# A change to a kernel

A Trainium2 kernel in raw Bass. Each change is traced through the code before it is run; then its result is given, and at the end why.

## The inputs

From the reference program:

~~~python
D_MODEL = 1024
BATCH = 1
SEQ = 512
DEPTH = 1
PLE_DIM = 256
MIX_WIDTH = D_MODEL
ATTN_WIDTH = MIX_WIDTH // 2
CONV_WIDTH = MIX_WIDTH - ATTN_WIDTH
V_DIM = 64
NOPE_DIM = 64
ROPE_DIM = 32
N_ATTN_HEADS = ATTN_WIDTH // V_DIM
Q_RANK = D_MODEL // 4
KV_RANK = D_MODEL // 4
N_CONV_GROUPS = 8
CONV_K = 3
IN_COLS = Q_RANK + KV_RANK + ROPE_DIM + 3 * CONV_WIDTH
D_FF = ((8 * D_MODEL // 3 + 255) // 256) * 256
ROPE_THETA = 10000.0
Q_BLOCK = 128
EPS = 1e-6
DEPTH_2 = 2
CHUNK = 64
N_MIXERS = 2
RET_HEADS = 4
RET_DK = D_MODEL // RET_HEADS
RET_DV = 2 * RET_DK
RET_QK = RET_HEADS * RET_DK
RET_VW = RET_HEADS * RET_DV
ROPE_BASE = 10000.0
ATT_HEADS = 16
ATT_DH = D_MODEL // ATT_HEADS
PAST_CHUNKS = 8
BAND_PAST = PAST_CHUNKS * CHUNK
BAND = (PAST_CHUNKS + 1) * CHUNK
MAX_REL = 256
REL_TABLE = MAX_REL + CHUNK
D_FF_2 = 4 * D_MODEL
_drawn_inputs = setup_inputs
def setup_inputs(seed=0):
    out = dict(first_inputs(seed))
    for name, value in second_inputs(seed + 1).items():
        if name != "x":
            out[name + "_2"] = value
    return out
def setup_inputs(seed=0):
    import zlib
    import numpy as np
    out = dict(_drawn_inputs(seed))
    spreads = {}
    factors = {'ple_norm': 3.065,
     'mix_norm_g_2': 4.024,
     'ret_gn_g_2': 8.0,
     'att_rel_bias_2': 8.0,
     'mlp_norm_g_2': 3.259}
    for name, (base, spread) in spreads.items():
        noise = np.random.default_rng([zlib.crc32(name.encode()), seed]).standard_normal(out[name].shape)
        drawn = base * np.exp(spread * noise) if base else spread * noise
        out[name] = __import__('jax').numpy.asarray(drawn.astype(out[name].dtype))
    for name, factor in factors.items():
        out[name] = (out[name] * factor).astype(out[name].dtype)
    return out
~~~

## The kernel

This version passes the check below. Parts that the changes do not touch are left out, as marked.

~~~python
from contextlib import ExitStack
import concourse.bass as bass
from concourse import mybir
F32 = mybir.dt.float32
F32R = mybir.dt.float32r
I32 = mybir.dt.int32
ALU = mybir.AluOpType
ACT = mybir.ActivationFunctionType
P = 128
S = 512
D = 1024
KD = D // P
CH = 2048
EPS = 1e-6
MASKED = -3.0e38
# ... lines 16 to 37 left out
MLP_GROUPS = 4
# ... lines 39 to 48 left out
    def __init__(self, prev, groups, iters=1):
        self.chunks, self.groups, self.iters = len(groups), sum(groups), iters
        self.upto = [sum(groups[:j]) for j in range(len(groups) + 1)]
        self.prev = prev
        self.chunk0, self.raw0, self.group0, self.pair0 = prev.end() if prev else (0, 0, 0, (0, 0))
        self.odd = self.group0 % 2
        self.pair = tuple((self.groups + (p == self.odd)) // 2 for p in (0, 1))
        assert iters == 1 or self.chunks % 2 == 0
        assert self.raw0 % 2 == self.chunk0 % 2
# ... lines 58 to 65 left out
    def chunk(self, j, i=0):
        return Chunk(self, j, i)
    def group(self, pos, i=0):
        return Group(self, pos, i)
class Chunk:
    def __init__(self, ph, j, i):
        self.slot = (ph.chunk0 + j) % 2
        self.number = ph.chunk0 + j + i * ph.chunks
        self.loads = ((ph.raw0 + j) // 2 + 1) * 16 + i * (ph.chunks // 2 * 16)
        self.early = isinstance(self.number, int) and self.number < 2
        first = isinstance(i, int) and i == 0 and j < 2 and ph.prev is not None
        self.raw_free = ph.prev.raw_free(j) if first else self.number - 1
        if j >= 2:
            self.two_before = ph.group0 + i * ph.groups + ph.upto[j - 1]
        elif j == 1 and not self.early:
            self.two_before = ph.group0 + i * ph.groups
        elif not self.early:
            self.two_before = ph.group0 - ph.prev.last_groups()
class Group:
    def __init__(self, ph, pos, i):
        self.pair = (pos + ph.odd) % 2
        self.done = ph.group0 + pos + 1 + i * ph.groups
        self.empty = (ph.pair0[self.pair] + pos // 2) * 2 + i * (2 * ph.pair[self.pair])
        self.virgin = isinstance(self.empty, int) and self.empty == 0
# ... lines 90 to 93 left out
class Mlp:
    BLOCKS, LOADS, UPS, TAKEN, PARTS = 11, 7, 4, 9, 12
    A11, A12, S3, M, A21, S1, S4 = range(4, 11)
    AT_ONCE = (S1, S4)
    Q1, Q7, Q6, Q2, Q4, Q5, Q3 = 1, 2, 3, 4, 5, 6, 8
    def __init__(self, prev, layer):
        self.prev, self.layer, self.first = prev, layer, MLP_GROUPS * layer
        self.chunk0, self.raw0, self.group0, self.pair0 = prev.end()
# ... lines 102 to 108 left out
    def ready(self, g, b, half):
        return self.chunk0 + 2 * (self.BLOCKS * g + b) + half + 1
    def done(self, g, b, half):
        return self.group0 + 2 * (self.BLOCKS * g + b) + half + 1
    def released(self, g, b, half):
# ... lines 114 to 118 left out
        before = divmod(n - 2, self.BLOCKS)
# ... lines 120 to 132 left out
    def taken(self, g, product):
        return (self.first + g) * self.TAKEN + product
    def part(self, g, n):
        return (self.first + g) * self.PARTS + n
    def sums(self, g, n):
        return (self.first + g) * 8 + n
# ... lines 139 to 153 left out
FFN_LAST = Phase(FFN, [1] * 10)
GATE = Phase(FFN_LAST, [1] * 4)
RET = Phase(GATE, [1, 1, 1, 1, 1, 1, 2, 2], RH)
MLP_A = Mlp(RET, 0)
ATT_ORDER = [(kind, g) for kind, g in zip("qkvqkvqkvqkvoooo", (0, 0, 0, 1, 1, 1, 2, 2, 2, 3, 3, 3, 0, 1, 2, 3))]
ATT = Phase(MLP_A, [4 if kind == "o" else 1 for kind, _ in ATT_ORDER])
# ... lines 160 to 166 left out
def pair_at(quarter):
    return divmod(quarter - ATT_FIRST, ATT_EVERY) if quarter >= ATT_FIRST else (-1, -1)
# ... lines 169 to 178 stand in the diff
N_MIX = Norm(None, 8, 8)
N_Q = Norm(N_MIX, 2, 2)
N_KV = Norm(N_Q, 2, 2)
N_CONVG = Norm(N_KV, 4, 4)
N_ATTG = Norm(N_CONVG, 4, 4)
N_POST = Norm(N_ATTG, 8, 0)
N_FFN = Norm(N_POST, 8, 8)
N_PLE = Norm(N_FFN, 8, 0, halves=True)
# ... lines 187 to 196 stand in the diff
 conv_ur conv_tap conv conv_out0 conv_out1 conv_read conv_inv att_weighed w_part kv_hi q_rope qr_hi qr_lo q_nope_hi r_squared ext_built mask_set
 pair_s pair_mx pair_nmx pair_exp pair_rs pair_p pair_t pair_hi pair_lo pair_pv pair_shift pair_o
 post_x o_zero ffn_hi ffn_lo ple_x ple_xhi ple_xlo ple_n ple_e
# ... lines 200 to 208 stand in the diff
        def sb(name, shape, dt=F32):
            return ctx.enter_context(nc.sbuf_tensor(name, shape, dt))
        s = {name: ctx.enter_context(nc.semaphore(name)) for name in SEMAPHORES}
        raw_ready = [s["raw_ready0"], s["raw_ready1"]]
# ... lines 213 to 217 left out
        hn_hi = sb("hn_hi", [P, KD, S], F32R)
        hn_lo = sb("hn_lo", [P, KD, S], F32R)
# ... lines 220 to 225 left out
        raw = sb("raw", [P, 2, CH])
# ... lines 227 to 230 left out
        tab = sb("tab", [P, 2, S])
        aux_at = nc.sbuf_base
        aux = sb("aux", [P, 4, S])
        ident = sb("ident", [P, P])
        ones_r = sb("ones_r", [P, P], F32R)
        ones = ones_r[:, :].bitcast(F32)
# ... lines 237 to 244 left out
        small = sb("small", [P, 5, 8])
        gain_pair = sb("gain_pair", [P, 2])
        rstd = sb("rstd", [P, S])
        ps = ctx.enter_context(nc.psum_tensor("ps", [P, 8, S], F32))
        ssq, sq, tmp, r_bc = scr[:, 0, :], scr[:, 1:3, :], scr[:, 3:5, :], scr[:, 5, :]
        sflat = scr[:, :, :].rearrange("p a b -> p (a b)")
        mx, nmx, sm, rs, r_col = (small[:, n, :] for n in range(5))
# ... lines 252 to 287 left out
        FFN_SPLIT = 2
# ... lines 289 to 291 left out
        GATE_SPLIT = 4
        GATE_ORDER = tuple(range(GATE_SPLIT, KD)) + tuple(range(GATE_SPLIT))
        gate_e_hi, gate_e_lo = hid_lo[:, 8:12, :], hid_lo[:, 12:16, :]
# ... lines 295 to 315 left out
        class Pair:
            scale = 1.0
            def __init__(self, p):
                self.p = self.nth = p
# ... lines 320 to 357 left out
        class TwoPair(Pair):
            negated = (7, 8)
            def __init__(self, p):
                self.p, self.group, self.half = p, p // 2, p % 2
                self.nth = ONE_PAIRS + p
                self.slot = 8 * (self.group % 2)
                self.other = ATT.group(ATT.upto[1 + (ATT_FIRST + ATT_EVERY * p) // 4])
                self.merged = p < ATT_PAIRS - 1
# ... lines 366 to 394 left out
        x_tok = o_buf[:, :, :].rearrange("p (t h) s -> p t (h s)", t=4)
        u_squared = x
# ... lines 397 to 413 left out
        def part_of(what, n):
# ... lines 415 to 418 left out
            if what == "b":
                return u_squared[:, 2 * n:2 * n + 2, 0:256], [ap[:, B21, rows, :] for ap in hid_blocks]
            return sum_of(what, n), [ap[:, T_AT[what], rows, :] for ap in hid_blocks]
        def sum_of(what, n):
# ... lines 423 to 428 stand in the diff
        def ret_score(j):
# ... lines 430 to 434 left out
        def _(sp):
# ... lines 436 to 473 left out
            sp.wait_ge(s["conv_out0"], 2)
            sp.wait_ge(s["conv_out1"], 2)
            sp.dma_start(aux[:, 2:4, :].rearrange("p a (b c) -> p (a b) c", b=2),
                         T["p"][0, 0].rearrange("(t p) c -> p t c", p=P)).then_inc(s["rows_in"], 16)
            for m in range(2, 4):
                load(WOUT.chunk(m), w_out[m], KD)
# ... lines 480 to 486 stand in the diff
                for j in range(pairs):
                    load(ph.chunk(2 * j, i), w_gate[g * 4 + j], KD)
                    load(ph.chunk(2 * j + 1, i), w_up[g * 4 + j], KD)
            down = T["w_down"][0, 0:2048, :].rearrange("(g k p) (m c) -> g m p k c", p=P, k=8, c=256)
# ... lines 491 to 515 left out
            def load_mlp(ml, aux_free, last):
# ... lines 517 to 522 left out
                for g in range(MLP_GROUPS):
# ... lines 524 to 529 left out
                    for half in range(2):
                        sp.dma_start(a21[:, half, :].rearrange("p (k c) -> p k c", k=2),
                                     w2[g, 0, 1, :, 2 * half:2 * half + 2, :]).then_inc(s["a21_in"], 16)
                    if g == 0:
                        sp.wait_ge(*aux_free)
                    else:
                        sp.wait_ge(s["w_lo_ready"], ml.ready(g - 1, ml.S4, 1))
# ... lines 537 to 543 stand in the diff
                    load_raw(g, 5, w2[g, 1, 0], 4)
                    load_raw(g, 6, w2[g, 1, 1], 4)
                    if g + 1 < MLP_GROUPS:
# ... lines 547 to 576 left out
        def _(pool):
# ... lines 578 to 632 left out
            before = (FFN_LAST.chunk0 + 6 - first) // 2
# ... lines 634 to 674 left out
        def _(pe):
# ... lines 676 to 691 left out
            def product(c, g, kt, cols, m0, act_hi, act_lo, act_wait=None, ks=None, start=True, stop=True):
                hi = w_hi[:, c.slot, 0:kt * cols].rearrange("p (k c) -> p k c", k=kt)
                lo = w_lo[:, c.slot, 0:kt * cols].rearrange("p (k c) -> p k c", k=kt)
                ks = ks or range(kt)
                if start:
                    group_empty(g)
                for k in ks:
                    if act_wait is not None:
                        act_wait(k)
                    for m in range(2):
                        at = slice((m0 + m) * P, (m0 + m) * P + P)
                        ins = three(ps[:, g.bank(m), :], hi[:, k, at], lo[:, k, at],
                                    act_hi[:, k, :], act_lo[:, k, :], start and k == ks[0], stop and k == ks[-1])
                if stop:
                    ins.then_inc(s["group_done"], 1)
                return ins
# ... lines 708 to 714 left out
            def stat_halves(norm, half, halves=sq_halves):
                pe.wait_ge(s["norm_acc"], norm.acc0 + norm.n + half)
                if half == 0:
                    pe.wait_ge(s["norm_ln"], norm.index)
                ins = pe.matmul(ps[:, 7, :], ones_r[:, :], halves[:, half, :],
                                start=half == 0, stop=half == 1, skip_group_check=True)
                if half:
                    ins.then_inc(s["norm_stat"], 1)
            def stat_columns(norm):
                pe.wait_ge(s["norm_acc"], norm.acc0 + norm.n - 1)
                for t in range(4):
                    ins = pe.matmul(ps[:, 6, t:t + 1], ssq[:, t * P:(t + 1) * P], ones[:, 0:1], start=True, stop=True)
                ins.then_inc(s["col_stat"], 1)
# ... lines 728 to 812 left out
            def pair_scores(a, tiles):
                p = a.p
                for t in tiles:
# ... lines 816 to 818 left out
                        pe.wait_ge(a.sem("mx"), 8 * a.nth + 2)
# ... lines 820 to 825 left out
                    last = len(parts[0]) - 1
# ... lines 827 to 837 left out
                pe.wait_ge(a.sem("mx"), 8 * a.nth + 2)
# ... lines 839 to 936 left out
            def ffn_new(k):
                pe.wait_ge(s["norm_lo"], N_FFN.out0 + FFN_ORDER.index(k) + 1)
# ... lines 939 to 941 left out
                    stat(N_FFN)
# ... lines 943 to 949 stand in the diff
                    for m in range(2):
                        at = slice(m * P, m * P + P)
                        ins = three(ps[:, 4 + m, :], hi[:, k, at], lo[:, k, at], ffn_e_hi[:, k, :], ffn_e_lo[:, k, :],
                                    k == 0, k == FFN_SPLIT - 1)
                ins.then_inc(s["apart_done"], 1)
# ... lines 955 to 982 left out
            def gate_product(m, ks, wait, start=True, stop=True):
                return product(GATE.chunk(m), GATE.group(m), KD, 256, 0, hn_hi, hn_lo, wait, ks, start, stop)
            def gate_new(k):
# ... lines 986 to 994 stand in the diff
                pe.wait_ge(s["gate_e_lo"], k + 1)
                for m in range(2):
                    at = slice(m * P, m * P + P)
                    ins = three(ps[:, 4 + m, :], hi[:, k, at], lo[:, k, at], gate_e_hi[:, k, :], gate_e_lo[:, k, :],
                                k == 0, k == GATE_SPLIT - 1)
            ins.then_inc(s["apart_done"], 1)
# ... lines 1001 to 1095 left out
                    pe.wait_ge(s["mlp_up_taken"], ml.ups(g, m - 2))
# ... lines 1097 to 1148 left out
            def mlp(ml, norm, kept, between=None):
                def in_second(k):
                    if k >= 4:
                        to_tokens(kept, k - 4)
                    if 3 <= k < 5:
                        stat_halves(norm, k - 3)
                def in_third(k):
                    if k < 4:
                        to_tokens(kept, 4 + k)
                for g in range(MLP_GROUPS):
                    for m in range(4):
                        mlp_up(ml, g, m, normed(norm) if (g, m) == (0, 0) else None,
                               {(0, 1): in_second, (0, 2): in_third}.get((g, m)))
                    if g:
                        pe.wait_ge(s["mlp_taken"], ml.taken(g - 1, ml.Q2))
                    else:
                        pe.wait_ge(s["x_copied"], kept + KD)
                    for b, act_block, bank, opens in PRODUCTS:
                        if b == ml.A12:
                            pe.wait_ge(s["mlp_up_taken"], ml.ups(g, 3))
                        if b == ml.M:
                            pe.wait_ge(s["mlp_taken"], ml.taken(g, ml.Q1))
                        if b == ml.A21:
                            pe.wait_ge(s["mlp_taken"], ml.taken(g, ml.Q7))
                        if b == ml.S1:
                            pe.wait_ge(s["mlp_taken"], ml.taken(g, ml.Q6))
                        mlp_product(ml, g, b, act_block, bank, opens,
                                    between if g == MLP_GROUPS - 1 and b == ml.S4 else None)
            def to_features(f):
                if f == 4:
                    pe.wait_ge(s["mlp_taken"], MLP_A.taken(MLP_GROUPS - 1, Mlp.Q5 + 1))
# ... lines 1180 to 1186 stand in the diff
            def late_features():
                for f in range(4, KD):
# ... lines 1189 to 1223 left out
            def att_new(k):
                if k in (6, 0):
                    for f in ((0, 1) if k == 6 else (2, 3)):
# ... lines 1227 to 1238 stand in the diff
                    a = PAIRS[p]
                    if phase == 0:
                        if a.half == 0:
                            pe.wait_ge(s["att_in_lo"], a.group * 4 + 4)
# ... lines 1243 to 1245 left out
                            pe.wait_ge(a.sem("mx"), 8 * a.nth + 2)
# ... lines 1247 to 1254 left out
                        pair_values(a, 0)
                        pair_transposes(a, 1)
# ... lines 1257 to 1263 stand in the diff
                act.wait_ge(raw_ready[c.slot], c.loads)
                if not c.early:
                    act.wait_ge(s["group_done"], c.two_before)
                act.activation(w_hi[:, c.slot, 0:columns], raw[:, c.slot, 0:columns], ACT.Copy)\
                    .then_inc(s["w_hi_ready"], 1)
# ... lines 1269 to 1288 left out
            def square(norm, t, src, into=sq):
                if t == 0:
                    if norm.index:
                        act.wait_ge(s["norm_stat"], norm.index)
                    act.activation(ssq, src, ACT.Square).then_inc(s["norm_sq"], 1)
                else:
                    used = norm.acc0 + max(0, t - 2)
# ... lines 1296 to 1307 stand in the diff
                    .then_inc(s["norm_ln"], 1)
                act.wait_ge(s["norm_ln"], norm.index + 1)
                act.activation(r, r, ACT.Exp, scale=-0.5).then_inc(s["norm_r"], 1)
            def hi_tile(norm, t, dst):
                before = N_MIX.split + (N_CONVG.split if norm is N_ATTG else 0)
                act.wait_ge(s["norm_tmp"], norm.out0 - before + t + 1)
# ... lines 1314 to 1334 left out
            def x_kept(f):
# ... lines 1336 to 1440 left out
            def pair_exps(a, b):
                act.wait_ge(a.sem("nmx"), 2 * a.nth + b + 1)
                for t in range(4):
                    col = slice(4 * b + t, 4 * b + t + 1)
                    act.activation(a.score_sb(b, t), a.score_sb(b, t), ACT.Exp, bias=nmx[:, col],
                                   accum_out=sm[:, col]).then_inc(a.sem("exp"), 1)
# ... lines 1447 to 1516 left out
            for m, following in enumerate((WOUT.chunk(2), WOUT.chunk(3), PROJ.chunk(0), None)):
# ... lines 1518 to 1521 left out
                for t in range(2):
                    act.wait_ge(pair_free[g.pair], g.freed(t))
                    square(N_POST, 2 * m + t, o_buf[:, 2 * m + t, :])
# ... lines 1525 to 1535 stand in the diff
            split(FFN.chunk(0))
            copy_e(0)
            rsqrt(N_POST, D)
# ... lines 1539 to 1558 left out
            def gate_up(ph, i, g_hid, pairs, first=False):
                for j in range(pairs):
# ... lines 1561 to 1576 left out
                    columns = 6 * 256 if ph is FFN_LAST and j == pairs - 1 else CH
# ... lines 1578 to 1597 left out
            for m in range(4):
                g = FFN_LAST.group(6 + m)
                group_ready(g)
                if m < 3:
                    split(FFN_LAST.chunk(8 + m), 6 * 256 if m < 2 else CH)
                for t in range(2):
                    act.wait_ge(pair_free[g.pair], g.freed(t))
# ... lines 1605 to 1611 stand in the diff
            split(FFN_LAST.chunk(11))
            rsqrt(N_FPOST, D)
            for n, t in enumerate(GATE_ORDER):
                if t == 0:
                    act.wait_ge(s["gate_old_done"], 1)
# ... lines 1617 to 1658 left out
            def values_hi(h):
                for t in range(4):
# ... lines 1661 to 1665 left out
                    act.activation(o_buf[:, 4 + t, :], ps[:, g.bank(t % 2), :], ACT.Copy, scale=r_col[:, t:t + 1],
                                   accum_out=sm[:, t:t + 1]).then_inc(pair_free[g.pair], 1)
# ... lines 1668 to 1670 left out
            def head(h, first=False, last=False):
                if not first:
# ... lines 1673 to 1679 stand in the diff
                        split(RET.chunk(n + 2, h))
# ... lines 1681 to 1730 left out
            def mlp(ml, norm, turned):
# ... lines 1732 to 1737 left out
                    act.wait_ge(s["mlp_up_taken"], ml.ups(g, m))
# ... lines 1739 to 1744 left out
                        act.wait_ge(s["mlp_sq"], ml.ups(g, n))
# ... lines 1746 to 1751 left out
                for g in range(MLP_GROUPS):
                    last = g == MLP_GROUPS - 1
# ... lines 1754 to 1786 left out
            split(ATT.chunk(0))
            def gained_back(n):
                f = ATT_X_ORDER[n]
# ... lines 1790 to 1811 stand in the diff
                if kind == "v":
                    group_ready(g)
                    for t in range(4):
                        at = slice((t % 2) * 256, (t % 2) * 256 + 256)
                        act.activation(token_parts(four, t)[0], ps[:, g.bank(t // 2), at].rearrange("p (h c) -> p h c", h=4),
                                       ACT.Copy, scale=r_col[:, t:t + 1]).then_inc(s["att_in_hi"], 1)
                elif kind != "o":
                    for m in range(2):
# ... lines 1820 to 1828 stand in the diff
            split(ATT.chunk(3))
            take(1)
            def pair_out_hi(p):
                if p == 5:
                    act.wait_ge(s["group_done"], ATT.group(ATT.upto[ATT_ORDER.index(("v", 3))]).done)
# ... lines 1834 to 1870 left out
            pair_out_hi(ATT_PAIRS - 1)
# ... lines 1872 to 1884 stand in the diff
                act.activation(r_col[:, t:t + 1], r_col[:, t:t + 1], ACT.Exp, scale=-0.5).then_inc(s["col_r"], 1)
            def token_scaled(t):
                act.wait_ge(s["fin_weighed"], 2 * t + 2)
# ... lines 1888 to 1903 stand in the diff
        def _(dve):
            def sums(norm, t, squares=sq):
                dve.wait_ge(s["norm_sq"], norm.sq0 + t + 1)
                if t >= 2:
                    dve.wait_ge(s["norm_acc"], norm.acc0 + t - 1)
                dve.tensor_tensor(ssq, ssq, squares[:, t % 2, :], ALU.add).then_inc(s["norm_acc"], 1)
                if norm.halves and t == norm.n - 1:
                    dve.wait_ge(s["norm_acc"], norm.acc0 + norm.n - 1)
                    halves = aux_halves if norm is N_PLE else sq_halves
                    dve.tensor_copy(halves[:, 0, :], ssq).then_inc(s["norm_acc"], 1)
                    dve.wait_ge(s["norm_acc"], norm.acc0 + norm.n)
                    dve.tensor_tensor(halves[:, 1, :], ssq, halves[:, 0, :].bitcast(F32), ALU.subtract)\
                        .then_inc(s["norm_acc"], 1)
# ... lines 1917 to 2096 left out
                                             ALU.max, mx[:, col:col + 1]).then_inc(a.sem("mx"), 1)
            def pair_negated(a, b):
                dve.wait_ge(a.sem("mx"), 8 * a.nth + a.negated[b])
# ... lines 2100 to 2212 left out
            dve.tensor_tensor(gain_pair[:, :], gains[:, at:at + 2], gains[:, then:then + 2], ALU.mult)\
                .then_inc(s["gain_pair"], 1)
            sums(N_POST, 1)
            mix_out(1)
            for f in range(2):
                dve.wait_ge(s["p_hi"], f + 1)
# ... lines 2219 to 2233 stand in the diff
            for t in range(4, 6):
                sums(N_POST, t)
# ... lines 2236 to 2256 left out
                dve.tensor_tensor(aux[:, 2 + m, :], ps[:, 4 + m, :], r_bc, ALU.mult).then_inc(s["apart_scaled"], 1)
# ... lines 2258 to 2264 left out
            def ffn(ph, i, g_hid, kt, next_norm=None):
# ... lines 2266 to 2274 left out
                            dve.tensor_tensor(sq[:, m, :], aux[:, 2 + m, :], r_bc, ALU.mult).then_inc(s["apart_sum"], 1)
# ... lines 2276 to 2299 left out
                for m in range(4):
                    g = ph.group(kt + m, i)
                    group_ready(g)
                    for t in range(2):
                        add_to(g, t, o_buf[:, 2 * m + t, :])
                        if next_norm and 2 * m + t >= 2:
# ... lines 2306 to 2314 stand in the diff
                                                     gate_e_hi[:, t, :].bitcast(F32), ALU.mult, ALU.subtract)\
                                .then_inc(s["gate_e_lo"], 1)
# ... lines 2317 to 2346 left out
                dve.tensor_tensor(aux[:, 2 + m, :], ps[:, 4 + m, :], r_bc, ALU.mult).then_inc(s["apart_scaled"], 1)
# ... lines 2348 to 2350 left out
                dve.tensor_tensor(aux[:, 2 + m, :], aux[:, m, :], aux[:, 2 + m, :], ALU.add).then_inc(s["apart_sum"], 1)
# ... lines 2352 to 2384 left out
            for n in range(4):
                at = slice(n * 512, n * 512 + 512)
                ins = dve.tensor_tensor(w_lo[:, c.slot, at], raw[:, c.slot, at], w_hi[:, c.slot, at].bitcast(F32),
                                        ALU.subtract)
            ins.then_inc(s["w_lo_ready"], 1)
# ... lines 2390 to 2396 stand in the diff
            dve.wait_ge(s["tab_scaled"], 2)
            dve.wait_ge(s["decay_in"], 16)
            def head(h, last_head=False):
                last = RET.group(1, h)
                dve.wait_ge(pair_free[last.pair], last.empty)
# ... lines 2402 to 2481 left out
            def mlp(ml, norm, kept, finish):
# ... lines 2483 to 2486 left out
                        dve.wait_ge(s["mlp_sq"], ml.ups(g, m) - 1)
# ... lines 2488 to 2492 left out
                    dve.tensor_tensor(lo_part, src, hi_part.bitcast(F32), ALU.subtract).then_inc(s["mlp_lo"], 1)
                def t3(g, n):
                    low_rows, high_rows = u_squared[:, 2 * n:2 * n + 2, 256:512], sum_of("t3", n)
                    dve.wait_ge(s["mlp_sq"], ml.ups(g, 2 + n))
                    dve.tensor_tensor(high_rows, high_rows, low_rows, ALU.subtract).then_inc(s["mlp_sum"], 1)
# ... lines 2498 to 2516 left out
                    dve.tensor_tensor(s3, s3, half_source(ml, g, ml.A21, half), ALU.add).then_inc(s["m_summed"], 1)
                def take(g, product, b, half, f, t, bank, op, tiles=slice(0, 2)):
                    dve.wait_ge(s["group_done"], ml.done(g, b, half))
                    before = ml.taken(g, product) - 1
# ... lines 2521 to 2523 left out
                    dve.tensor_tensor(o, o, ps[:, bank + tiles.start:bank + tiles.stop, :], op).then_inc(s["mlp_taken"], 1)
                dve.wait_ge(s["norm_r"], norm.index + 1)
                for g in range(MLP_GROUPS):
                    last = g == MLP_GROUPS - 1
# ... lines 2528 to 2569 left out
                    half_lo(ml, g, ml.S4, 0)
# ... lines 2571 to 2576 stand in the diff
                        half_lo(ml, g + 1, 0, 0)
                        half_lo(ml, g + 1, 0, 1)
                        take(g, ml.Q3, ml.S4, 0, 0, 1, X, ALU.add, slice(0, 1))
# ... lines 2580 to 2585 stand in the diff
                    dve.wait_ge(s["norm_hi"], N_ATT.out0 + n + 1)
                    dve.scalar_tensor_tensor(hn_lo[:, f, :], back_ps(f), gain("mix_norm_g_2", 8 + f),
                                             hn_hi[:, f, :].bitcast(F32), ALU.mult, ALU.subtract).then_inc(s["norm_lo"], 1)
# ... lines 2589 to 2595 stand in the diff
                    at = HALVES[half]
                    ins = dve.tensor_tensor(w_lo[:, c.slot, at], raw[:, c.slot, at], w_hi[:, c.slot, at].bitcast(F32),
                                            ALU.subtract)
                ins.then_inc(s["w_lo_ready"], 1)
                take_last(0)
                back_lo(0)
                back_lo(1)
# ... lines 2603 to 2630 stand in the diff
                    g = ATT.group(ATT.upto[j])
                    group_ready(g)
                    before = four * 4 + 2 * "qk".index(kind)
                    if before:
                        dve.wait_ge(s["att_in_lo"], before)
# ... lines 2636 to 2737 left out
            def to_end(take_last):
                def weighed(t, f):
                    at = slice(512 * f, 512 * f + 512)
# ... lines 2741 to 2756 stand in the diff
                    weighed(t, 0)
# ... lines 2758 to 2760 left out
                for t in range(2, 4):
                    weighed(t, 1)
                    take_last(t - 2)
                    dve.wait_ge(s["mlp_taken"], last + t - 1)
# ... lines 2765 to 2771 stand in the diff
        "ret_gn_g_2", "ret_w_out_2", "att_w_in_2", "att_rel_bias_2", "att_w_out_2", "mlp_norm_g_2",
# ... lines 2773 to 2776 left out
    half = ROPE // 2
# ... lines 2778 to 2809 left out
~~~

## The check

Each version is built for the chip and then run in the instruction-level simulator with its race detector on. The run must end, and the outputs must be finite and agree with the reference within bounds. A version can fail by a data race, a semaphore race, a deadlock, NaN or inf, wrong values, a read of memory that it has not written, or a refusal by the build. The simulator fills memory that was never written with NaN and refuses most reads of bytes that still belong to an earlier tile.

## Change 1, to the kernel above

~~~diff
--- before.py
+++ after.py
@@ -169,10 +169,10 @@
 MLP_B = Mlp(ATT, 1)
 ATT_X_ORDER = (4, 5, 6, 7, 0, 1, 2, 3)
 class Norm:
-    def __init__(self, prev, n, split, halves=False):
+    def __init__(self, prev, n, split, halves=False, by_tokens=False):
         self.n, self.split, self.halves = n, split, halves
-        self.added = n + 1 if halves else n - 1
-        self.index = prev.index + 1 if prev else 0
+        self.added = 0 if by_tokens else n + 1 if halves else n - 1
+        self.index = prev.index + (not by_tokens) if prev else 0
         self.sq0 = prev.sq0 + prev.n if prev else 0
         self.acc0 = prev.acc0 + prev.added if prev else 0
         self.out0 = prev.out0 + prev.split if prev else 0
@@ -187,10 +187,10 @@
 N_FPOST = Norm(N_PLE, 8, 0)
 N_RET = Norm(N_FPOST, 8, 8, halves=True)
 N_MLPA = Norm(N_RET, 8, 8, halves=True)
-N_ATT = Norm(N_MLPA, 8, 8, halves=True)
+N_ATT = Norm(N_MLPA, 0, 8, by_tokens=True)
 N_MLPB = Norm(N_ATT, 8, 8, halves=True)
 SEMAPHORES = """first_in0 first_in1 first_in2 first_in3 first_hi rows_in pos_in ident_in kr_in ext_in ext_out bias_in0
- bias_in1 bias_in2 bias_in3 decay_in ret_tab_in krep_done out_done raw_ready0 raw_ready1 w_hi_ready w_lo_ready group_done
+ bias_in1 bias_in2 bias_in3 decay_in tab_in krep_done out_done raw_ready0 raw_ready1 w_hi_ready w_lo_ready group_done
  pair_free0 pair_free1 memset_done gains_t gains_ready x_t x_copied p_t p_hi p_lo
  norm_sq norm_acc norm_stat norm_ln norm_r col_stat col_ln col_r norm_tmp norm_hi norm_lo
  angle sin_done table kr_hi kr_lo kr_done krope krope_hi krope_lo
@@ -200,9 +200,9 @@
  ret_part ret_tmp ret_qk_hi ret_qk_lo ret_v ret_v_hi ret_s ret_sd ret_s_hi ret_s_lo ret_pv ret_o
  ret_v_mean ret_v_lo ret_sq ret_acc ret_var ret_ln ret_rstd ret_ys ret_gate ret_y ret_y_hi ret_y_lo
  two_ohi two_olo
- gain_pair ffn_old_hi ffn_old_lo apart_done apart_scaled apart_sum gate_old_hi gate_old_lo gate_old_done gate_e_hi gate_e_lo gate_sig gate_read
- mlp_up_taken mlp_sq mlp_sum mlp_hi mlp_lo mlp_taken s3_in s3_added a21_in s1_added m_summed s4_added x_kept final_g_in
- att_in_hi att_in_lo tab_scaled ffn_silu ffn_part fin_sq fin_sum fin_weighed fin_left fin_right""".split()
+ gain_pair old_hi old_lo apart_done apart_scaled apart_sum gate_old_done gate_e_hi gate_e_lo gate_sig gate_read
+ mlp_up_taken mlp_sq mlp_sum mlp_hi mlp_lo mlp_taken s3_in s3_added a21_in s1_added m_summed s4_added
+ att_in_hi att_in_lo tab_scaled ffn_silu ffn_part token_sq token_sum r_diagonal r_spread r_row fin_weighed fin_left fin_right""".split()
 def build(nc, T, out):
     ext_rows = nc.dram_tensor("ext_rows", (H2, 64, EXT), F32, kind="Internal").ap()
     with ExitStack() as ctx:
@@ -423,6 +423,7 @@
             at = 2 * n + (4 if what in ("t3", "t2") else 0)
             half = slice(256, 512) if what in ("t3", "t1") else slice(0, 256)
             return u_squared[:, at:at + 2, half]
+        diagonal = tmp[:, 0, :]
         def back_ps(f):
             other = ATT.group(1).bank(0)
             return ps[:, {4: 4, 5: 5, 6: 6, 7: 7, 0: other, 1: other + 1, 2: 4, 3: 5}[f], :]
@@ -480,7 +481,7 @@
             load(PROJ.chunk(0), T["w_ple_proj"][0].rearrange("(k p) c -> p k c", p=P), 2)
             sp.wait_ge(s["norm_stat"], N_ATTG.index + 1)
             sp.wait_ge(s["att_weighed"], 4)
-            sp.dma_start(tab[:, :, :], T["c_ret_rope"]).then_inc(s["ret_tab_in"], 16)
+            sp.dma_start(tab[:, :, :], T["c_ret_rope"]).then_inc(s["tab_in"], 16)
             w_gate = T["w_gate"][0].rearrange("(k p) (m c) -> m p k c", p=P, c=256)
             w_up = T["w_up"][0].rearrange("(k p) (m c) -> m p k c", p=P, c=256)
             def load_ffn(ph, i, g, pairs):
@@ -537,7 +538,7 @@
                     sp.dma_start(s3_m_s4.rearrange("p (k c) -> p k c", k=4), w2[g, 1, 0]).then_inc(s["s3_in"], 16)
                     if g == 0 and last:
                         sp.dma_start(g_final, bass.AP(T["final_norm_g_2"].tensor, 0, [[0, P], [1, D]]))\
-                            .then_inc(s["final_g_in"], 16)
+                            .then_inc(s["tab_in"], 16)
                     for m in range(2, 4):
                         load_raw(g, m, w1[g, m], KD)
                     load_raw(g, 4, w2[g, 0, 0], 4)
@@ -943,7 +944,7 @@
             def ffn_first():
                 c = FFN.chunk(0)
                 chunk_ready(c)
-                pe.wait_ge(s["ffn_old_lo"], 2 * FFN_SPLIT)
+                pe.wait_ge(s["old_lo"], 2 * FFN_SPLIT)
                 product(c, FFN.group(0), KD, 256, 0, ffn_x_hi, ffn_x_lo, None, range(FFN_SPLIT), stop=False)
                 hi, lo = (ap[:, c.slot, :].rearrange("p (k c) -> p k c", k=KD) for ap in (w_hi, w_lo))
                 for k in range(FFN_SPLIT):
@@ -986,9 +987,9 @@
                 pe.wait_ge(s["ple_xlo"], GATE_ORDER.index(k) + 1)
             c = GATE.chunk(0)
             chunk_ready(c)
-            gate_product(0, range(GATE_SPLIT - 1), lambda k: pe.wait_ge(s["gate_old_lo"], k + 1), stop=False)
+            gate_product(0, range(GATE_SPLIT - 1), lambda k: pe.wait_ge(s["old_lo"], 2 * FFN_SPLIT + k + 1), stop=False)
             stat(N_FPOST)
-            gate_product(0, range(GATE_SPLIT - 1, GATE_SPLIT), lambda k: pe.wait_ge(s["gate_old_lo"], k + 1),
+            gate_product(0, range(GATE_SPLIT - 1, GATE_SPLIT), lambda k: pe.wait_ge(s["old_lo"], 2 * FFN_SPLIT + k + 1),
                          start=False, stop=False).then_inc(s["gate_old_done"], 1)
             hi, lo = (ap[:, c.slot, :].rearrange("p (k c) -> p k c", k=KD) for ap in (w_hi, w_lo))
             for k in range(GATE_SPLIT):
@@ -1180,7 +1181,7 @@
                 if f == 0:
                     pe.wait_ge(s["mlp_taken"], MLP_A.taken(MLP_GROUPS - 1, Mlp.Q3 + 1))
                 if f == 2:
-                    pe.wait_ge(s["x_kept"], 2)
+                    pe.wait_ge(s["x_copied"], 2 * KD + 2)
                 for t in range(4):
                     ins = pe.transpose(back_ps(f)[:, t * P:(t + 1) * P], x_tok[:, t, f * P:(f + 1) * P], ident[:, :])
                 ins.then_inc(s["x_t"], 1)
@@ -1227,12 +1228,14 @@
                         to_features(f)
                 pe.wait_ge(s["norm_lo"], N_ATT.out0 + ATT_X_ORDER.index(k) + 1)
             product(ATT.chunk(0), ATT.group(0), KD, 256, 0, hn_hi, hn_lo, att_new, ATT_X_ORDER)
-            pe.wait_ge(s["x_kept"], KD)
-            stat_columns(N_ATT)
-            for half in range(2):
-                stat_halves(N_ATT, half)
             chunk_ready(ATT.chunk(1))
-            product(ATT.chunk(1), ATT.group(1), KD, 256, 0, hn_hi, hn_lo)
+            pe.wait_ge(s["x_copied"], 2 * KD + 6)
+            for k in range(KD):
+                product(ATT.chunk(1), ATT.group(1), KD, 256, 0, hn_hi, hn_lo, None, [k], k == 0, k == KD - 1)
+                if k == 0:
+                    pe.wait_ge(s["x_copied"], 3 * KD)
+                    pe.wait_ge(s["r_diagonal"], 1)
+                    pe.matmul(ps[:, 7, :], ones[:, :], diagonal, start=True, stop=True).then_inc(s["r_spread"], 1)
             for quarter in range(ATT_QUARTERS):
                 p, phase = pair_at(quarter)
                 if 0 <= p < ATT_PAIRS:
@@ -1257,7 +1260,7 @@
                     if phase == 5:
                         pair_values(a, 1)
                 att_quarter(2 + quarter // 4, quarter % 4)
-            mlp(MLP_B, N_MLPB, 2 * KD)
+            mlp(MLP_B, N_MLPB, 3 * KD)
         @block.scalar
         def _(act):
             def split(c, columns=CH):
@@ -1296,12 +1299,17 @@
                     if used:
                         act.wait_ge(s["norm_acc"], used)
                     act.activation(into[:, t % 2, :], src, ACT.Square).then_inc(s["norm_sq"], 1)
-            def rsqrt_columns(nth, dim, columns=ps[:, 6, 0:4]):
-                act.wait_ge(s["col_stat"], nth + 1)
+            def rsqrt_columns(nth, dim, columns, what, count):
+                act.wait_ge(s[what], count)
                 act.activation(r_col[:, 0:4], columns, ACT.Ln, scale=1.0 / dim, bias=eps[:, 0:1])\
                     .then_inc(s["col_ln"], 1)
                 act.wait_ge(s["col_ln"], nth + 1)
                 act.activation(r_col[:, 0:4], r_col[:, 0:4], ACT.Exp, scale=-0.5).then_inc(s["col_r"], 1)
+            unused = raw[:, :, :].rearrange("p a (b c) -> p (a b) c", c=512)
+            def token_square(ml, t, f, taken, into):
+                act.wait_ge(s["mlp_taken"], ml.taken(MLP_GROUPS - 1, taken))
+                act.activation(into, x_tok[:, t, 512 * f:512 * f + 512], ACT.Square,
+                               accum_out=mx[:, 2 * t + f:2 * t + f + 1]).then_inc(s["token_sq"], 1)
             def rsqrt(norm, dim, r=r_bc):
                 act.wait_ge(s["norm_stat"], norm.index + 1)
                 act.activation(r, ps[:, 7, :], ACT.Ln, scale=1.0 / dim, bias=eps[:, 0:1])\
@@ -1525,11 +1533,11 @@
                 if m == 0:
                     for t in range(FFN_SPLIT):
                         act.activation(ffn_x_hi[:, t, :], x[:, t, :], ACT.Copy, scale=gain("ffn_pre_norm", t))\
-                            .then_inc(s["ffn_old_hi"], 1)
+                            .then_inc(s["old_hi"], 1)
                     act.wait_ge(s["gain_pair"], 1)
                     for t in range(FFN_SPLIT):
                         act.activation(ffn_e_hi[:, t, :], o_buf[:, t, :], ACT.Copy, scale=gain_pair[:, t:t + 1])\
-                            .then_inc(s["ffn_old_hi"], 1)
+                            .then_inc(s["old_hi"], 1)
                     for f in range(2):
                         act.wait_ge(s["p_t"], f + 1)
                         act.activation(hid_hi[:, f, :], ps[:, 4 + f, :], ACT.Copy).then_inc(s["p_hi"], 1)
@@ -1605,7 +1613,7 @@
                     square(N_FPOST, 2 * m + t, o_buf[:, 2 * m + t, :])
                 for t in range(GATE_SPLIT):
                     if m == 0:
-                        act.activation(hn_hi[:, t, :], x[:, t, :], ACT.Copy).then_inc(s["gate_old_hi"], 1)
+                        act.activation(hn_hi[:, t, :], x[:, t, :], ACT.Copy).then_inc(s["old_hi"], 1)
                     if m == 1:
                         act.activation(gate_e_hi[:, t, :], o_buf[:, t, :], ACT.Copy,
                                        scale=gain("ffn_post_norm", t)).then_inc(s["gate_e_hi"], 1)
@@ -1673,7 +1681,7 @@
                     split(RET.chunk(1, h))
                 for n in range(2):
                     if first and n == 0:
-                        rsqrt_columns(0, D)
+                        rsqrt_columns(0, D, ps[:, 6, 0:4], "col_stat", 1)
                         rsqrt(N_RET, D)
                     group_ready(RET.group(n, h))
                     if n or not first:
@@ -1790,22 +1798,24 @@
                 act.wait_ge(s["x_t"], 2 * KD + n + 1)
                 act.activation(hn_hi[:, f, :], back_ps(f), ACT.Copy, scale=gain("mix_norm_g_2", 8 + f))\
                     .then_inc(s["norm_hi"], 1)
-            def square_back(n):
-                act.wait_ge(s["x_kept"], n + 1)
-                square(N_ATT, n, x[:, ATT_X_ORDER[n], :])
+            spare = u_squared
+            def square_back(t, f, taken):
+                token_square(MLP_A, t, f, taken, spare[:, 2 * t + f, :])
+            for t in range(2):
+                for f in range(2):
+                    square_back(t, f, Mlp.Q4)
+            for t in range(2, 4):
+                square_back(t, 1, Mlp.Q5 + t - 2)
             for n in range(4):
                 gained_back(n)
-            for n in range(2):
-                square_back(n)
-            for n in range(4, 6):
-                gained_back(n)
-            for n in range(2, 4):
-                square_back(n)
-            for n in range(6, 8):
+            square_back(2, 0, Mlp.Q3)
+            square_back(3, 0, Mlp.Q3 + 1)
+            rsqrt_columns(1, D, sm[:, 0:4], "token_sum", 4)
+            for n in range(4, 8):
                 gained_back(n)
             split(ATT.chunk(1))
-            for n in range(4, 8):
-                square_back(n)
+            act.wait_ge(s["r_spread"], 1)
+            act.activation(r_bc, ps[:, 7, :], ACT.Copy).then_inc(s["r_row"], 1)
             def take(j):
                 kind, four = ATT_ORDER[j]
                 g, slot = ATT.group(ATT.upto[j]), 8 * (four % 2)
@@ -1820,9 +1830,6 @@
                         act.wait_ge(pair_free[g.pair], g.freed(m))
                         act.activation(hid_hi[:, slot + 2 * "qk".index(kind) + m, :], att_tmp[m], ACT.Copy)\
                             .then_inc(s["att_in_hi"], 1)
-            rsqrt_columns(1, D)
-            rsqrt(N_ATT, D)
-            act.wait_ge(s["col_r"], 2)
             split(ATT.chunk(2))
             take(0)
             group_ready(ATT.group(1))
@@ -1872,13 +1879,8 @@
             next_split(52)
             gained_x(N_MLPB, [ATT.group(ATT.groups - n) for n in (4, 3, 2, 1)], "mlp_norm_g_2", 8, MLP_B)
             mlp(MLP_B, N_MLPB, 3 * KD)
-            unused = raw[:, :, :].rearrange("p a (b c) -> p (a b) c", c=512)
-            def token_square(t, f, taken):
-                act.wait_ge(s["mlp_taken"], MLP_B.taken(MLP_GROUPS - 1, taken))
-                act.activation(unused[:, 2 * t + f, :], x_tok[:, t, 512 * f:512 * f + 512], ACT.Square,
-                               accum_out=mx[:, 2 * t + f:2 * t + f + 1]).then_inc(s["fin_sq"], 1)
             def token_rsqrt(t):
-                act.wait_ge(s["fin_sum"], t + 1)
+                act.wait_ge(s["token_sum"], 4 + t + 1)
                 act.activation(r_col[:, t:t + 1], sm[:, t:t + 1], ACT.Ln, scale=1.0 / D, bias=eps[:, 0:1])\
                     .then_inc(s["col_ln"], 1)
                 act.wait_ge(s["col_ln"], 3 + t)
@@ -1888,16 +1890,18 @@
                 act.wait_ge(s["col_r"], 3 + t)
                 act.activation(y_tok[:, t, 0:512], y_tok[:, t, 0:512], ACT.Copy, scale=r_col[:, t:t + 1])\
                     .then_inc(s["fin_left"], 1)
+            def square_at_end(t, f, taken):
+                token_square(MLP_B, t, f, taken, unused[:, 2 * t + f, :])
             for t in range(2):
-                token_square(t, 1, Mlp.Q4)
-                token_square(t, 0, Mlp.Q4)
+                square_at_end(t, 1, Mlp.Q4)
+                square_at_end(t, 0, Mlp.Q4)
             for t in range(2):
                 token_rsqrt(t)
             for t in range(2):
                 token_scaled(t)
             for t in range(2, 4):
-                token_square(t, 1, Mlp.Q5 + t - 2)
-                token_square(t, 0, Mlp.Q3 + t - 2)
+                square_at_end(t, 1, Mlp.Q5 + t - 2)
+                square_at_end(t, 0, Mlp.Q3 + t - 2)
                 token_rsqrt(t)
                 token_scaled(t)
         @block.vector
@@ -2219,15 +2223,15 @@
                 dve.tensor_tensor(hid_lo[:, f, :], ps[:, 4 + f, :], hid_hi[:, f, :].bitcast(F32),
                                   ALU.subtract).then_inc(s["p_lo"], 1)
             for t in range(FFN_SPLIT):
-                dve.wait_ge(s["ffn_old_hi"], t + 1)
+                dve.wait_ge(s["old_hi"], t + 1)
                 dve.scalar_tensor_tensor(ffn_x_lo[:, t, :], x[:, t, :], gain("ffn_pre_norm", t),
                                          ffn_x_hi[:, t, :].bitcast(F32), ALU.mult, ALU.subtract)\
-                    .then_inc(s["ffn_old_lo"], 1)
+                    .then_inc(s["old_lo"], 1)
             for t in range(FFN_SPLIT):
-                dve.wait_ge(s["ffn_old_hi"], FFN_SPLIT + t + 1)
+                dve.wait_ge(s["old_hi"], FFN_SPLIT + t + 1)
                 dve.scalar_tensor_tensor(ffn_e_lo[:, t, :], o_buf[:, t, :], gain_pair[:, t:t + 1],
                                          ffn_e_hi[:, t, :].bitcast(F32), ALU.mult, ALU.subtract)\
-                    .then_inc(s["ffn_old_lo"], 1)
+                    .then_inc(s["old_lo"], 1)
             for t in range(2, 4):
                 sums(N_POST, t)
             mix_out(2)
@@ -2306,9 +2310,9 @@
                             sums(next_norm, 2 * m + t - 1)
                     for t in range(GATE_SPLIT if next_norm else 0):
                         if m == 0:
-                            dve.wait_ge(s["gate_old_hi"], t + 1)
+                            dve.wait_ge(s["old_hi"], 2 * FFN_SPLIT + t + 1)
                             dve.tensor_tensor(hn_lo[:, t, :], x[:, t, :], hn_hi[:, t, :].bitcast(F32), ALU.subtract)\
-                                .then_inc(s["gate_old_lo"], 1)
+                                .then_inc(s["old_lo"], 1)
                         if m == 1:
                             dve.wait_ge(s["gate_e_hi"], t + 1)
                             dve.scalar_tensor_tensor(gate_e_lo[:, t, :], o_buf[:, t, :], gain("ffn_post_norm", t),
@@ -2390,7 +2394,7 @@
             for t in range(3, KD):
                 sums(N_RET, t)
             cos, sin = tab[:, 0, :], tab[:, 1, :]
-            dve.wait_ge(s["ret_tab_in"], 16)
+            dve.wait_ge(s["tab_in"], 16)
             dve.wait_ge(s["norm_r"], N_RET.index + 1)
             for table in (cos, sin):
                 dve.tensor_tensor(table, table, r_bc, ALU.mult).then_inc(s["tab_scaled"], 1)
@@ -2571,6 +2575,10 @@
                     take(g, ml.Q2, ml.A11, 1, 0, 0, Z, ALU.add)
                     take(g, ml.Q4, ml.A21, 1, 1, 0, Y, ALU.add)
                     half_lo(ml, g, ml.S4, 1)
+                    if last and ml is MLP_A:
+                        dve.wait_ge(s["w_lo_ready"], ml.ready(g, ml.S4, 1))
+                        for h in range(4):
+                            dve.memset(aux[0:64, h, 448:512], MASKED).then_inc(s["mask_set"], 1)
                     take(g, ml.Q5, ml.S1, 0, 1, 1, X, ALU.subtract, slice(0, 1))
                     take(g, ml.Q5 + 1, ml.S1, 1, 1, 1, X, ALU.subtract, slice(1, 2))
                     if not last:
@@ -2580,6 +2588,10 @@
                         take(g, ml.Q3 + 1, ml.S4, 1, 0, 1, X, ALU.add, slice(1, 2))
                     else:
                         finish(lambda n: take(g, ml.Q3 + n, ml.S4, n, 0, 1, X, ALU.add, slice(n, n + 1)))
+            def token_sum(before, t):
+                dve.wait_ge(s["token_sq"], before + 2 * t + 2)
+                dve.tensor_tensor(sm[:, t:t + 1], mx[:, 2 * t:2 * t + 1], mx[:, 2 * t + 1:2 * t + 2], ALU.add)\
+                    .then_inc(s["token_sum"], 1)
             def into_attention(take_last):
                 def back_lo(n):
                     f = ATT_X_ORDER[n]
@@ -2589,7 +2601,7 @@
                 def back_kept(n):
                     f = ATT_X_ORDER[n]
                     dve.wait_ge(s["x_t"], 2 * KD + n + 1)
-                    dve.tensor_copy(x[:, f, :], back_ps(f)).then_inc(s["x_kept"], 1)
+                    dve.tensor_copy(x[:, f, :], back_ps(f)).then_inc(s["x_copied"], 1)
                 c = ATT.chunk(0)
                 dve.wait_ge(s["w_hi_ready"], c.number + 1)
                 for half in range(2):
@@ -2603,28 +2615,27 @@
                 take_last(1)
                 back_lo(2)
                 back_lo(3)
+                for t in range(4):
+                    token_sum(0, t)
                 back_kept(0)
                 back_kept(1)
                 back_lo(4)
                 back_lo(5)
+                dve.wait_ge(s["col_r"], 2)
+                dve.tensor_tensor(diagonal.rearrange("p (t c) -> p t c", t=4),
+                                  ident[:, :].unsqueeze(1).to_broadcast([P, 4, P]),
+                                  r_col[:, 0:4].unsqueeze(2).to_broadcast([P, 4, P]), ALU.mult)\
+                    .then_inc(s["r_diagonal"], 1)
                 back_kept(2)
                 back_kept(3)
-                sums(N_ATT, 1)
                 back_kept(4)
                 back_kept(5)
                 back_lo(6)
                 back_lo(7)
-                for n in range(2, 4):
-                    sums(N_ATT, n)
-                for n in range(6, 8):
-                    back_kept(n)
-                    sums(N_ATT, n - 2)
-                for n in (6, 7):
-                    sums(N_ATT, n)
-                for h in range(4):
-                    dve.memset(aux[0:64, h, 448:512], MASKED).then_inc(s["mask_set"], 1)
+                back_kept(6)
+                back_kept(7)
             mlp(MLP_A, N_MLPA, KD, into_attention)
-            dve.wait_ge(s["norm_r"], N_ATT.index + 1)
+            dve.wait_ge(s["r_row"], 1)
             def scale(j):
                 kind, four = ATT_ORDER[j]
                 if kind in "qk":
@@ -2741,16 +2752,14 @@
                     dve.tensor_tensor(y_tok[:, t, at], x_tok[:, t, at], g_final[:, at], ALU.mult)\
                         .then_inc(s["fin_weighed"], 1)
                 def summed(t):
-                    dve.wait_ge(s["fin_sq"], 2 * t + 2)
-                    dve.tensor_tensor(sm[:, t:t + 1], mx[:, 2 * t:2 * t + 1], mx[:, 2 * t + 1:2 * t + 2], ALU.add)\
-                        .then_inc(s["fin_sum"], 1)
+                    token_sum(8, t)
                 def scaled_right(t):
                     dve.wait_ge(s["col_r"], 3 + t)
                     dve.wait_ge(s["fin_weighed"], 2 * t + 1)
                     dve.tensor_scalar(y_tok[:, t, 512:1024], y_tok[:, t, 512:1024], r_col[:, t:t + 1], None, ALU.mult)\
                         .then_inc(s["fin_right"], 1)
                 last = MLP_B.taken(MLP_GROUPS - 1, Mlp.Q5 + 1)
-                dve.wait_ge(s["final_g_in"], 16)
+                dve.wait_ge(s["tab_in"], 32)
                 dve.wait_ge(s["mlp_taken"], last)
                 for t in range(2):
                     weighed(t, 1)
@@ -2765,7 +2774,7 @@
                     weighed(t, 0)
                     summed(t)
                     scaled_right(t)
-            mlp(MLP_B, N_MLPB, 2 * KD, to_end)
+            mlp(MLP_B, N_MLPB, 3 * KD, to_end)
 _INS = ["x", "p", "positions", "mix_pre_norm", "w_in", "q_norm", "kv_norm", "w_uq", "w_ukv", "conv_w",
         "attn_group_norm", "conv_group_norm", "w_out", "mix_post_norm", "ffn_pre_norm", "w_gate", "w_up",
         "w_down", "ffn_post_norm", "w_ple_proj", "ple_norm", "w_ple_gate", "mix_norm_g_2", "ret_w_in_2",
~~~

### Trace

1. The diff in order.
 - `Norm` gains `by_tokens`; `N_ATT` becomes n=0, split=8. This touches the index of `N_ATT`, and index, sq0 and acc0 of `N_MLPB`.
 - Semaphores: `ret_tab_in` and `final_g_in` become `tab_in`; `ffn_old_*` and `gate_old_hi/lo` become `old_hi`, `old_lo`; `x_kept` becomes `x_copied`; `fin_sq`, `fin_sum` become `token_sq`, `token_sum`; `r_diagonal`, `r_spread`, `r_row` are new.
 - `diagonal = tmp[:, 0, :]`.
 - PE: the stat of `N_ATT` is replaced by one ones-by-diagonal matmul into bank 7, placed inside the product of `ATT.chunk(1)`.
 - ACT: `rsqrt_columns` takes its source and wait as arguments; `token_square` writes `mx`; `square_back` squares token halves into `x` as scratch; bank 7 is copied to `r_bc`.
 - DVE: the mask memsets move into `mlp`; `token_sum` is shared; the diagonal product is added; the order in `into_attention` changes.
 - The x_copied base of `MLP_B` becomes 3*KD on PE and DVE.

2. Norm counters. `N_ATT.index` = `N_MLPA.index`, and `N_MLPB.index` is one more. With n=0 and added=0, `N_MLPB.sq0` and `acc0` start where `N_MLPA` ended. No `norm_sq`, `norm_acc`, `norm_stat`, `norm_ln` or `norm_r` increment remains for `N_ATT`: `square(N_ATT…)`, `sums(N_ATT…)`, `stat_halves(N_ATT…)` and `rsqrt(N_ATT, D)` are all removed. `out0` still advances by 8, matching eight `gained_back` and eight `back_lo`. The counts agree.

3. `old_hi` and `old_lo`. ACT increments `old_hi` 2+2 for FFN, then 4 for the gate. DVE waits `t + 1`, `FFN_SPLIT + t + 1`, and `2 * FFN_SPLIT + t + 1`, which is 5 to 8. `old_lo` reaches 4, then 8; PE waits 4, then 5 to 8. Each semaphore has one incrementing engine, so this closes.

4. `tab_in`. The first DMA gives 16, and DVE waits 16 before the RET tables are scaled. The second is issued under `g == 0 and last`, in the last MLP's loads, whose SP stream waits on progress long after RET. DVE then waits 32. Can the wait for 16 be met by a mixture of the two? Not with the second issued that late.

5. `x_copied`. After `MLP_A` (base KD) it is 2*KD = 16. Eight `back_kept` take it to 24. `to_features(2)` waits 18: bank 4 is reused after f=4, the first kept. The product of group 1 waits 22: `back_kept(4)` and `(5)` read `other` and `other + 1`, group 1's banks. Bank 7 held f=7, kept by `back_kept(3)`; PE waits `3 * KD` before writing it. The `MLP_B` base of 24 agrees on PE and DVE.

6. Spread matmul. `ones` is fp32 and `diagonal[p, t, c]` = ident[p, c] * r_col[p, t], so the sum over p gives r_col[c, t] at column t*128+c. That is the token order of `x_tok[:, t, …]` in `to_features`. The 512 fp32 columns fit one bank. By the Trainium skill's PSUM page `first_mm` clears only that bank's bits, so group 1's partial sum in another bank survives. `product` called with `[k]` starts only at k=0 and stops only at k=7. ACT reads the bank after `r_spread`, and DVE multiplies with `r_bc` only after `r_row`.

7. Scratch in `x`. Squares go to `spare[:, 2 * t + f, :]`, all eight tiles of `x`. `back_kept(0)` writes x[:, 4]. Can it overtake the square of (2,0), which also writes tile 4? `token_sum(0, 3)` stands before it on DVE and waits `token_sq` >= 8, after all eight squares. Closed.

8. Deadlock between ACT and DVE. ACT's `square_back(2, 0, Q3)` needs DVE's `take_last(0)`, and (3,0) needs `take_last(1)`; both stand before `back_lo(2)`. `rsqrt_columns` waits `token_sum` >= 4, for which DVE needs norm_hi +4, given by `gained_back(0..3)`, and the eight squares. DVE waits `col_r` >= 2 after `back_lo(5)`; ACT issues that Exp before `gained_back(4)`. No cycle.

9. `token_sum(0, t)` against the order of the squares. ACT's order and `token_sq` after each:
 - (0,0) 1, (0,1) 2, (1,0) 3, (1,1) 4, from the first double loop;
 - (2,1) 5, (3,1) 6, from `for t in range(2, 4): square_back(t, 1, …)`;
 - (2,0) 7 and (3,0) 8, after four `gained_back`.
 Each writes `mx[:, 2 * t + f:2 * t + f + 1]`, so (2,0) writes column 4 as increment 7. DVE runs `dve.wait_ge(s["token_sq"], before + 2 * t + 2)`, which gives 2, 4, 6, 8 for t = 0..3. For t=0 columns 0 and 1 are done at 2, and for t=1 columns 2 and 3 at 4. For t=2 the read is columns 4 and 5; column 5 was increment 5, but column 4 is increment 7, and the wait is 6.

10. Does another wait order increment 7 before that read? Before `token_sum(0, 2)` DVE has `take_last(1)`, then `back_lo(2)` and `back_lo(3)`. `back_lo(3)` waits `norm_hi` >= out0+4, met by `gained_back(3)`, which stands on ACT just before `square_back(2, 0, Mlp.Q3)`. The first wait that covers it is t=3's 8, one instruction too late. Nothing printed holds DVE back: ACT's 512-column Square with its accumulator write runs beside `back_lo(3)` and the small sums. The write of mx column 4 and DVE's read of it are unordered.

11. The final use. `square_at_end` goes (0,1),(0,0),(1,1),(1,0),(2,1),(2,0),(3,1),(3,0), so 8+2t+2 always covers both halves of t; `token_rsqrt` waits 4+t+1. The ending is sound, and only the attention use interleaves t=2 and t=3.

12. Mask memsets. They follow a wait on `w_lo_ready` for the last S4 half, the last consumer of the staged weights in view, and so look ordered; the aliases in `aux` are left out.

13. Weighing. Step 10 is a missing order on every schedule: a wait of 6 where 7 is required. The detector should report ACT's accumulator write against DVE's read of `mx[:, 4:5]`. A stale sum giving a wrong r for tokens 256 to 383 would be the consequence on an unlucky timing, but the race is met first. No earlier fault was found. The forecast is a data race.

Verdict before the run: it fails with a data race (chance of passing: 4 in 100).

### Result

The version failed with a data race.

~~~text
RaceCondition: Single-core race (core 0)
READ(small) without proper synchronization with prior op WRITE(small) which is Activation instruction #755, but this READ is only synchronized with Activation instructions through #754.
Prior Instruction I-11905 : ACT Activation wait:S[mlp_taken]>=35 out=[dt.float32@x_set+2048:[[4096, 128], [1, 512]], dt.float32@small_set+4:[[40, 128], [1, 1]]] in=[dt.float32@o_buf_set+2048:[[4096, 128], [1, 512]], 0, 1, 0] func=ActivationFunctionType.Square  update:S[token_sq]++1
Current Instruction I-14767 : DVE TensorTensor wait:S[token_sq]>=6 out=[dt.float32@small_set+18:[[40, 128], [1, 1]]] in=[dt.float32@small_set+4:[[40, 128], [1, 1]], dt.float32@small_set+5:[[40, 128], [1, 1]]] op=AluOpType.add  update:S[token_sum]++1
~~~

## Trying a fix

Steps 9 and 10 found it. `small_set+4` is `mx` column 4; the DVE add writes `small_set+18`, `sm` column 2. Its wait is `token_sq` >= 6, while ACT's square of (2,0) is increment 7. The repair must supply 7 for t = 2; the other counts already cover their reads.

~~~diff
--- before.py
+++ after.py
@@ -2589,6 +2589,6 @@
                     else:
                         finish(lambda n: take(g, ml.Q3 + n, ml.S4, n, 0, 1, X, ALU.add, slice(n, n + 1)))
-            def token_sum(before, t):
-                dve.wait_ge(s["token_sq"], before + 2 * t + 2)
+            def token_sum(squared, t):
+                dve.wait_ge(s["token_sq"], squared)
                 dve.tensor_tensor(sm[:, t:t + 1], mx[:, 2 * t:2 * t + 1], mx[:, 2 * t + 1:2 * t + 2], ALU.add)\
                     .then_inc(s["token_sum"], 1)
@@ -2616,6 +2616,6 @@
                 back_lo(2)
                 back_lo(3)
-                for t in range(4):
-                    token_sum(0, t)
+                for t, squared in enumerate((2, 4, 7, 8)):
+                    token_sum(squared, t)
                 back_kept(0)
                 back_kept(1)
@@ -2753,5 +2753,5 @@
                         .then_inc(s["fin_weighed"], 1)
                 def summed(t):
-                    token_sum(8, t)
+                    token_sum(8 + 2 * t + 2, t)
                 def scaled_right(t):
                     dve.wait_ge(s["col_r"], 3 + t)
~~~

The attention sums now wait 2, 4, 7 and 8, so both columns of each token tile are written before their add; the ending keeps 10, 12, 14 and 16. No deadlock comes with 7: both `take_last` calls and four `back_lo` stand before the sums, and ACT's squares need nothing later from DVE. The remaining risk is a fault hidden behind this race, in the moved mask memsets or in the scratch squares over `x`, whose aliases are partly left out. Chance of passing: 77 in 100.

The patched version passed the check.

The run confirms that the patched version, not run on a chip, passes the check, and that the risk named in the forecast, in the memsets and the scratch squares, did not show. The patch cures the fault and gives up no part of the change: 7 is the smallest count that covers both columns of t = 2. The ending keeps its counts 10, 12, 14 and 16, and the code shows no other caller to mend.

## Why change 1 failed

The rule is in the code: a count on one semaphore covers only increments up to that count, in the order in which ACT issues them. Before the change `fin_sq` served the ending alone, where both halves of a token tile are squared before the next tile, so `2 * t + 2` was right; the attention statistics went through `norm_sq` and `sums`, tile by tile.

On a chip the engines run independently and synchronise only through semaphores, by the Trainium skill's architecture page, so DVE could read an old column 4 and give tokens 256 to 383 a wrong scale (not run).

The trace in hindsight. The trace reached the real cause. Step 9 decided it by recounting the squares against the waits, and step 10 ruled out another ordering; both hold. The first result settles that no earlier wait covers column 4. The patched version keeps the sharing of `tab_in`, the `x_copied` counts, the diagonal matmul and the moved memsets, so its pass bears out what steps 4, 5, 6 and 12 say of them, for the simulator only. Steps 2, 4 and 12 rested partly on left-out lines.

To carry over. When a shared helper waits for a count computed from its index, list the producer's increments in issue order at each caller; if one caller interleaves the items, the formula that suits the other can be too low for an item moved later, and the read then races unless another wait orders it.
